# A change to a kernel

A Trainium2 kernel in raw Bass. Each change is traced through the code before it is run; then its result is given, and at the end why.

## The inputs

From the reference program:

~~~python
D_MODEL = 1024
BATCH = 1
SEQ = 512
DEPTH = 1
CHUNK = 64
Q_BLOCK = 128
EPS = 1e-6
DN_HEADS = 8
DN_DK = 128
DN_DV = 128
DN_CONV = 4
MLA_HEADS = 8
MLA_NOPE = 128
MLA_ROPE = 64
MLA_DV = 128
MLA_KV_RANK = 256
ROPE_THETA = 10000.0
D_FF = 2816
FFN_CONV = 3
DN_QK = DN_HEADS * DN_DK
DN_V = DN_HEADS * DN_DV
MLA_QD = MLA_HEADS * (MLA_NOPE + MLA_ROPE)
MLA_VD = MLA_HEADS * MLA_DV
IN_SPLITS = (DN_QK, DN_QK, DN_V, DN_V, DN_HEADS, DN_HEADS, MLA_QD, MLA_KV_RANK, MLA_ROPE, D_MODEL, D_MODEL)
D_IN = DN_QK * 2 + DN_V * 2 + DN_HEADS * 2 + MLA_QD + MLA_KV_RANK + MLA_ROPE + 2 * D_MODEL
PLE_DIM = 256
BRANCH_WIDTH = D_MODEL // 2
N_BRANCH = 4
SG_BLOCK = 128
SG_GROUPS = 4
SG_WIDTH = BRANCH_WIDTH
GLA_HEADS = 4
GLA_DK = 64
GLA_DV = BRANCH_WIDTH // GLA_HEADS
GLA_RANK = 16
GLA_TAU = 16.0
ATT_HEADS = 8
ATT_HD = BRANCH_WIDTH // ATT_HEADS
ATT_BAND = 9
MAX_REL = 256
REL_TABLE = CHUNK + MAX_REL
CONV_WIDTH = BRANCH_WIDTH
CONV_K = 31
D_FF_2 = 4 * D_MODEL
def setup_inputs(seed=0):
    out = dict(first_inputs(seed))
    for name, value in second_inputs(seed + 1).items():
        if name != "x":
            out[name + "_2"] = value
    return out
def setup_inputs(seed=0):
    import zlib
    import numpy as np
    out = dict(_drawn_inputs(seed))
    spreads = {}
    factors = {'norm1_w': 8.0,
     'dn_norm_w': 8.0,
     'mla_kv_norm_w': 8.0,
     'mla_w_uk': 3.143,
     'mla_q_norm_w': 8.0,
     'mla_k_norm_w': 8.0,
     'norm2_w': 7.398,
     'ffn_conv_b': 26.603,
     'sg_ln_g_2': 35.832,
     'sg_ln_b_2': 64.0,
     'gla_b_a_2': 16.563,
     'gla_norm_g_2': 31.984,
     'conv_dw_b_2': 70.896,
     'conv_ln_g_2': 200.0,
     'conv_ln_b_2': 200.0,
     'b_gate_2': 51.735,
     'norm3_g_2': 200.0,
     'b_ple_gate_2': 200.0,
     'norm1_g_2': 5.079,
     'sg_b_2': 25.296,
     'gla_w_a2_2': 4.927,
     'att_rel_bias_2': 31.533,
     'norm2_g_2': 8.0,
     'p_2': 8.0,
     'w_ple_gate_2': 8.0,
     'w_ple_2': 8.0}
    for name, (base, spread) in spreads.items():
        noise = np.random.default_rng([zlib.crc32(name.encode()), seed]).standard_normal(out[name].shape)
        drawn = base * np.exp(spread * noise) if base else spread * noise
        out[name] = __import__('jax').numpy.asarray(drawn.astype(out[name].dtype))
    for name, factor in factors.items():
        out[name] = (out[name] * factor).astype(out[name].dtype)
    return out
~~~

## The kernel

This version passes the check below. Parts that the changes do not touch are left out, as marked.

~~~python
from contextlib import ExitStack
import numpy as np
import concourse.bass as bass
from concourse import mybir
P = 128
S = 512
NT = 57
F32 = mybir.dt.float32
I32 = mybir.dt.int32
F32R = mybir.dt.float32r
ALU = mybir.AluOpType
ACT = mybir.ActivationFunctionType
# ... lines 13 to 16 left out
K_EPS, K_QB, K_INV, K_ONE, K_HPI, K_ZERO = 0, 1, 2, 3, 4, 5
# ... lines 18 to 32 left out
    for lv in range(6):
# ... lines 34 to 46 left out
class Queue:
    def __init__(self, sem):
        self.sem, self.n, self.items, self.seen = sem, 0, [], {}
# ... lines 50 to 54 left out
    def do(self, fn, after=(), sig=True):
# ... lines 56 to 58 left out
        self.items.append(("i", fn, self.sem if sig else None, 1))
        return (self.sem, self.n) if sig else None
    def dma(self, out, in_, ch, after=()):
        self.wait(after)
        ch.n += 16
        self.items.append(("i", lambda e: e.dma_start(out, in_), ch.sem, 16))
        return (ch.sem, ch.n)
# ... lines 66 to 73 left out
class Channel:
    def __init__(self, sem):
        self.sem, self.n = sem, 0
# ... lines 77 to 86 left out
        self.bufs, self.free, self.at = bufs, [None] * len(bufs), 0
        self.held = [False] * len(bufs)
    def get(self):
        n = len(self.bufs)
        i = next(j % n for j in range(self.at, self.at + n) if not self.held[j % n])
        self.at = i + 1
        self.held[i] = True
        return i, self.bufs[i], self.free[i]
    def put(self, i, tok):
        self.free[i] = tok
        self.held[i] = False
# ... lines 98 to 110 left out
def run(*gens):
    for g in gens:
        for _ in g:
            pass
# ... lines 115 to 134 left out
class Weights:
    def __init__(self, order, raw, chans, high, low, sp, ac, low_queue):
        self.order, self.seen = order, []
        self.raw, self.chans, self.high, self.low = Ring(raw), chans, Ring(high), low
        self.sp, self.ac, self.low_queue = sp, ac, low_queue
        self.loaded, self.parted, self.k = {}, {}, 0
        self.nd = self.ns = 0
    def load(self):
        split, kk, n, parts = self.order[self.nd]
        i, buf, fr = self.raw.get()
        v = buf[:, 0:kk * n].rearrange("p (k n) -> p k n", k=kk)
        for j, (src, off) in enumerate(parts):
            tok = self.sp.dma(v[:, :, off:off + src.shape[2]], src, self.chans[i], [fr] if j == 0 else ())
        self.loaded[self.nd] = (i, buf, v, tok)
        self.nd += 1
    def part(self):
        split, kk, n, parts = self.order[self.ns]
        if split:
            i, buf, v, tok = self.loaded.pop(self.ns)
            j, high, fr = self.high.get()
            low = self.low[j]
            m = kk * n
            t1 = self.ac.do(lambda e: e.activation(high[:, 0:m], buf[:, 0:m], ACT.Copy), [tok, fr])
            t2 = self.low_queue(self.ns).do(
                lambda e: e.tensor_tensor(low[:, 0:m], buf[:, 0:m], high[:, 0:m].bitcast(F32), ALU.subtract), [t1, fr])
            self.raw.put(i, t2)
# ... lines 161 to 166 stand in the diff
        self.seen.append((split, kk, n, parts))
        if self.order is None or len(self.order) <= k:
# ... lines 169 to 178 left out
def build(nc, D, out, order):
    ctx = ExitStack()
    with ctx:
        def sb(name, shape, dt=F32):
            return ctx.enter_context(nc.sbuf_tensor(name, shape, dt))
        def sem(name):
            return ctx.enter_context(nc.semaphore(name))
        CST = sb("cst", [P, NCONST])
        RAW = sb("wraw", [P, 3, 1024])
        WHI = sb("whi", [P, 3, 1024], F32R)
        WLO = sb("wlo", [P, 3, 1024], F32R)
        HHI = sb("hhi", [P, 8, S], F32R)
        HLO = sb("hlo", [P, 8, S], F32R)
# ... lines 192 to 194 left out
        MOD = sb("mod", [P, 64])
        SM = sb("small", [P, 512])
# ... lines 197 to 203 left out
        A = over("arena", 0, NT, F32)
# ... lines 205 to 211 left out
        PS = [ctx.enter_context(nc.psum_tensor(f"ps{i}", [P, S], F32)) for i in range(8)]
        pe, ve, ac, po, sp = (Queue(sem(f"s_{n}")) for n in ("pe", "ve", "ac", "po", "sp"))
        nch = [0]
        def channel():
            nch[0] += 1
            return Channel(sem(f"dma{nch[0]}"))
        ident = CST[:, C_ID:C_ID + P]
        ones = CST[:, C_ONE:C_ONE + P]
        def kcol(k, n=P):
            return CST[0:n, C_COL + k:C_COL + k + 1]
        PL = Ring([PS[i] for i in range(3)])
        PA = Ring([PS[i] for i in range(3, 8)])
        SR = Ring([SCR[:, i, :] for i in range(NSC)])
        low_share = [3]
        W = Weights(order, [RAW[:, i, :] for i in range(3)], [channel() for _ in range(3)],
                    [WHI[:, i, :] for i in range(3)], [WLO[:, i, :] for i in range(3)], sp, ac,
                    lambda k: po if k % low_share[0] == 0 else ve)
        HP = Pair([HHI[:, i, :] for i in range(8)], [HLO[:, i, :] for i in range(8)])
        def mm(o, l, r, start, stop, after=(), sig=False):
            return pe.do(lambda e: e.matmul(o, l, r, start=start, stop=stop), after, sig)
        def tr(o, i, after=(), sig=False, n=P):
            return pe.do(lambda e: e.transpose(o, i, CST[0:n, C_ID:C_ID + n]), after, sig)
        def act(o, i, f, after=(), bias=0.0, scale=1.0, accum=None):
            kw = {} if accum is None else {"accum_out": accum}
            return ac.do(lambda e: e.activation(o, i, f, bias=bias, scale=scale, **kw), after)
        def tt(q, o, a, b, op, after=()):
            return q.do(lambda e: e.tensor_tensor(o, a, b, op), after)
        def ts(q, o, a, s1, s2, op0, op1=None, after=()):
            if op1 is None:
                return q.do(lambda e: e.tensor_scalar(o, a, s1, None, op0), after)
            return q.do(lambda e: e.tensor_scalar(o, a, s1, s2, op0, op1), after)
        def stt(o, a, s, b, op0, op1, after=()):
            return ve.do(lambda e: e.scalar_tensor_tensor(out=o, in0=a, scalar=s, in1=b, op0=op0, op1=op1), after)
        def cp(q, o, i, after=()):
            return q.do(lambda e: e.tensor_copy(o, i), after)
        def ms(q, o, v, after=()):
            return q.do(lambda e: e.memset(o, v), after)
        def now():
            return [(q.sem, q.n) for q in (pe, ve, ac, po)]
        def split(pr, k, val, after, q):
            t1 = act(pr.hi[k], val, ACT.Copy, after)
            t2 = tt(q, pr.lo[k], val, pr.hi[k].bitcast(F32), ALU.subtract, [t1, after])
            pr.tok[k] = [t1, t2]
            return t2
        def rows(w, k0, kn, c0, n):
            return w[k0 * P:(k0 + kn) * P, c0:c0 + n].rearrange("(k p) n -> p k n", p=P)
        def mm3(o, wh, wl, xh, xl, start, stop, after=(), sig=False):
# ... lines 259 to 261 left out
        def slot_mm(bk, j, hv, lv, m, kk, k0, kn, X, after):
            for k in range(kk):
# ... lines 264 to 283 stand in the diff
            toks = [None] * 4
            for k0 in range(0, 8, 2):
                j, hv, lv, wt = W.get(True, 2, S, [(rows(w, k0, 2, c0, S), 0)])
                for b in range(4):
                    s = slice(b * P, (b + 1) * P)
                    for k in range(2):
                        kk = k0 + k
# ... lines 291 to 299 left out
        def rinv(srcs, dim, out_, ofree, bias=None, lhs=None):
            bi, bk, fr = PA.get()
            for n, (src, stok) in enumerate(srcs):
                si, sc, sf = SR.get()
                t = act(sc, src, ACT.Square, [stok, sf])
                l = ones if lhs is None or lhs[n] is None else lhs[n]
                t = mm(bk[:, :], l, sc, n == 0, n == len(srcs) - 1, [t, fr if n == 0 else None], sig=True)
                SR.put(si, t)
            t1 = act(out_, bk[:, :], ACT.Ln, [t, ofree], bias=kcol(K_EPS), scale=1.0 / dim)
            PA.put(bi, t1)
            return act(out_, out_, ACT.Exp, t1, scale=-0.5, bias=0.0 if bias is None else bias)
        class Squares:
            def __init__(self, tile, free):
                self.tile, self.tok, self.free = tile, None, free
            def add(self, src, after, q):
                if self.tok is None:
                    self.tok = act(self.tile, src, ACT.Square, [after, self.free])
                    return
                si, sc, sf = SR.get()
                t = act(sc, src, ACT.Square, [after, sf])
                self.tok = tt(q, self.tile, self.tile, sc, ALU.add, [t, self.tok])
                SR.put(si, self.tok)
            def rinv(self, dim, out_, ofree):
                bi, bk, fr = PA.get()
                t = mm(bk[:, :], ones, self.tile, True, True, [self.tok, fr], True)
                t1 = act(out_, bk[:, :], ACT.Ln, [t, ofree], bias=kcol(K_EPS), scale=1.0 / dim)
                PA.put(bi, t1)
# ... lines 327 to 332 stand in the diff
        chr_ = channel()
        ROW = [A[:, 16 + i, 0:P] for i in range(5)]
        colpos = {}
        at = [0, 0]
        t_rz = ms(po, A[:, 16:21, 0:P], 0.0)
        def vec(name, src, n, new=False):
            if new or at[1] + n > P:
                at[0] += 1
                at[1] = 0
            colpos[name] = (at[0], at[1])
            r = ROW[at[0]][at[1]:at[1] + n, :]
            at[1] += n
# ... lines 345 to 351 stand in the diff
        vec("dn", v2(D["dn_norm_w"]), 1)
        vec("kv", v2(D["mla_kv_norm_w"]), 2)
# ... lines 354 to 365 left out
        for nm in ("q", "k"):
            w = D[f"mla_{nm}_norm_w"]
            vec(nm + "n", w[:, 0:P], 1)
            g, r = at
            for hh in range(2):
                po.dma(ROW[g][r:r + 1, 64 * hh:64 * hh + 64], w[:, P:P + 64], chr_)
            colpos[nm + "r"] = (g, r)
            at[1] += 1
        vec("dnc", D["dn_conv_w"].rearrange("z j (k p) -> (z j k) p", p=P), 96, True)
# ... lines 375 to 380 stand in the diff
            t = tr(bk[:, i * P:(i + 1) * P], ROW[i], [t_rows, t_cst, t_rz], True)
        t_cols.append(cp(ve, COL[:, 0:4, :], bk[:, :].rearrange("p (a n) -> p a n", a=4), t))
        PA.put(bi, t_cols[-1])
        bi, bk, fr = PA.get()
        t = tr(bk[:, 0:P], ROW[4], (), True)
        t_cols.append(cp(ve, COL[:, 4, :], bk[:, 0:P], t))
        PA.put(bi, t_cols[-1])
        t_rowfree = t
        def col(name, j=0, n=P):
            g, r = colpos[name]
            return COL[0:n, g, r + j:r + j + 1]
# ... lines 392 to 400 stand in the diff
                i, buf, v, wt = W.get(False, 8, P, [(rows(D["w_ada"][0], 0, 8, part * 1024 + c * P, P), 0)])
                for k in range(8):
                    t = mm(bk[:, c:c + 1], v[:, k, :], SC[:, k:k + 1], k == 0, k == 7, [wt, fr, t_sc], sig=(k == 7))
# ... lines 404 to 409 stand in the diff
            PA.put(bi, t)
            if part in (1, 4):
# ... lines 412 to 455 stand in the diff
        def dn_evac(c):
            def f(m, bk, t):
                dst = A[:, c, :]
                si, sc, sf = SR.get()
                t0 = act(sc, bk[:, :], ACT.Copy, [t, sf, t_cols], scale=col("dnc", 3 * 24 + c))
                for j in (2, 1, 0):
                    s = 3 - j
                    t0 = stt(sc[:, s:S], bk[:, 0:S - s], col("dnc", j * 24 + c), sc[:, s:S], ALU.mult, ALU.add, t0)
                qkv_tok[c] = act(dst, sc, ACT.Silu, [t0, t_xfree])
# ... lines 465 to 494 stand in the diff
            t1 = act(tmp, tmp, ACT.Exp, t1)
            t1 = act(tmp, tmp, ACT.Ln, t1, bias=kcol(K_ONE, tmp.shape[0]))
# ... lines 497 to 504 left out
        TB, TG, TE, TD = (SM[:, 64 + 32 * i:96 + 32 * i] for i in range(4))
        EGL = SM[:, 192:256].rearrange("p (h n) -> p h n", h=8)
        bi, bk, fr = PA.get()
        for j, (src, tk) in enumerate(((BT, t_bt), (GC, t_gc), (DG, t_dg))):
# ... lines 509 to 512 left out
        t_td = act(TD, bk[:, 64:96], ACT.Exp, t)
        PA.put(bi, t_td)
        t_te = tt(ve, TE, TE, TB, ALU.mult, [t_te0, t_tb])
        def b4(x):
# ... lines 517 to 523 stand in the diff
            EG, Dm, Am, Xm, Xt, Bm = (A[:, 36 + 6 * w + i, :] for i in range(6))
            q, k, v = A[:, QB + h, :], A[:, KB + h, :], A[:, VB + h, :]
# ... lines 526 to 535 stand in the diff
            t_eg = act(EG, bk[:, :], ACT.Exp, [t, t_q])
            for b in range(4):
                t = ts(ve, b4(Dm)[:, b, :], bk[:, b * P:(b + 1) * P], TG[:, b * 8 + h:b * 8 + h + 1], 0.0,
# ... lines 539 to 544 stand in the diff
                t1 = mm(bk[:, s], k[:, s], k[:, s], True, True, [t_k, fr], True)
            t_a = tt(ve, Am, bk[:, :], Dm, ALU.mult, [t1, t_d, fr0])
# ... lines 547 to 562 left out
            yield
            def level(lv, after):
# ... lines 565 to 583 stand in the diff
                bi, bk, fr = PA.get()
                for b in range(4):
# ... lines 586 to 625 left out
        def prep_pairs():
            for h in range(0, 8, 2):
                yield from both(prep(h, 0), prep(h + 1, 1))
        ON = [A[:, 42 + h, :] for h in range(8)]
        QR = [A[:, 50 + j, :] for j in range(4)]
        CKV = [A[:, 54 + j, :] for j in range(2)]
        KR = A[:, 56, :]
        MQ = 4112
        MC = MQ + 1536
        MR = MC + 256
        GD = MR + 64
        qn_tok, qr_tok, ck_tok, kr_tok = [None] * 8, [None] * 4, [None] * 2, [None]
        def ck_evac(m, bk, t):
            ck_tok[m] = act(CKV[m], bk[:, :], ACT.Copy, t)
            return ck_tok[m]
# ... lines 641 to 656 stand in the diff
        O3 = A[:, QB:QB + 8, :]
        o_tok = []
        rec_end = []
        def recur():
# ... lines 661 to 703 left out
        def mla_proj():
            for j in range(4):
# ... lines 706 to 720 stand in the diff
        CS, SN = A[:, 21, :], A[:, 22, :]
        V3 = A[:, 8:16, :].rearrange("p (b a) n -> p b (a n)", b=4)
        PR = Ring([A[:, 24 + i, :] for i in range(2)])
# ... lines 724 to 740 left out
        si, sc, sf = SR.get()
# ... lines 742 to 760 left out
        def mla_norms():
# ... lines 762 to 783 left out
            for j in range(4):
# ... lines 785 to 791 left out
                squared = (ac.sem, ac.n)
# ... lines 793 to 867 left out
            yield
        def mla_heads():
# ... lines 870 to 884 stand in the diff
        GM = [A[:, i, :] for i in (38, 39, 40, 41, 29, 23, 21, 22)]
        mix_tok, gm_tok = [None] * 8, [None] * 8
        def ga_evac(m, bk, t):
            mix_tok[m] = act(MIX[m], bk[:, :], ACT.Sigmoid, [t, rec_end])
            return mix_tok[m]
        def gb_evac(m, bk, t):
# ... lines 891 to 895 left out
        def split_o():
            h_read = (pe.sem, pe.n)
# ... lines 898 to 901 left out
        def norms_then():
            yield from mla_norms()
# ... lines 904 to 916 stand in the diff
            split(OBP, k, ON[k], [ob_tok[k], att_end, HP.tok], po if k % 2 else ve)
        XR = [A[:, 42 + i, :] for i in range(8)]
        chr1 = channel()
        t = ac.dma(A[:, 42:50, :], D["xs1"].rearrange("k p n -> p k n"), chr1, [t_spill, OBP.tok])
        x_tok = [t] * 8
        def yb_evac(m, bk, t):
            t1 = tt(ve, GM[m], bk[:, :], GM[m], ALU.mult, [t, gm_tok[m]])
            t2 = tt(po, MIX[m], MIX[m], GM[m], ALU.add, [t1, mix_tok[m]])
# ... lines 925 to 931 stand in the diff
                sq_.add(XR[m], x_tok[m], po)
# ... lines 933 to 939 stand in the diff
        def ffn1():
            held = {}
            def ea(m, bk, t):
                si, sc, sf = SR.get()
                t0 = act(sc, bk[:, :], ACT.Identity, [t, sf], scale=col("fc", 2 * 22 + m), bias=col("fb", m))
                for s in (1, 2):
                    t0 = stt(sc[:, s:S], bk[:, 0:S - s], col("fc", (2 - s) * 22 + m), sc[:, s:S], ALU.mult, ALU.add, t0)
                held[m] = (si, sc, act(sc, sc, ACT.Gelu, t0))
                return t0
            def ev(m, bk, t):
                si, sc, tg = held.pop(m)
# ... lines 951 to 957 stand in the diff
        sq = Squares(A[:, 56, :], now())
        run(linear(D["ffn_w_down"][0], 22, 0, 1024, FP, res_evac(5, sq)))
# ... lines 960 to 962 left out
        t_spill = ac.dma(D["xs2"].rearrange("k p n -> p k n"), A[:, 42:50, :], chs2, [x_tok, now()])
        w2 = D["w_in_2"][0]
        SU, SV, GQ, GK, GV, GR, GA, AQ, AK, AV, CA, CG = 0, 512, 1024, 1280, 1536, 2048, 2560, 2576, 3088, 3600, 4112, 4624
        end3 = [end2, t_spill]
        y_tok = [[None] * 4 for _ in range(4)]
# ... lines 968 to 970 left out
        YAP = pair("ya", [(38, 4)], [(42, 4)])
        GLF = A[:, 8:13, :].rearrange("p a n -> p (a n)")
        GL = [GLF[:, 542 * i:542 * i + 542] for i in range(4)]
        YD = [A[:, 13 + i, :] for i in range(4)]
# ... lines 975 to 977 left out
        def cg_evac(m, bk, t):
            sig_[m] = act(GL[m][:, 30:542], bk[:, :], ACT.Sigmoid, [t, end3])
            return sig_[m]
        def ca_evac(m, bk, t):
# ... lines 982 to 988 stand in the diff
            for m in range(4):
                while gl_tok[m] is None:
# ... lines 991 to 1019 left out
        sv_tok = [None] * 4
        def su_evac(m, bk, t):
            y_tok[0][m] = act(YA[m], bk[:, :], ACT.Gelu_apprx_tanh, [t, end3])
# ... lines 1023 to 1029 stand in the diff
            t1 = act(st[:, 10:11], st[:, 9:10], ACT.Ln, t1, bias=kcol(K_EPS))
            t1 = act(st[:, 10:11], st[:, 10:11], ACT.Exp, t1, scale=-0.5)
# ... lines 1032 to 1038 stand in the diff
                t = tr(bk[:, g * P:(g + 1) * P], A[:, 29, g * P:(g + 1) * P], [t_sg, fr], True)
            t = cp(ve, A[:, 30, :], bk[:, :], [t, end3])
# ... lines 1041 to 1055 left out
        def merge(n, Y, first):
            for g in range(4):
# ... lines 1058 to 1062 left out
                def br(m, bk, t):
# ... lines 1064 to 1069 left out
                    mg_tok[m] = tt(po, MG[m], MG[m], sc, ALU.add, [t1, mg_tok[m]])
                    SR.put(si, mg_tok[m])
# ... lines 1072 to 1079 stand in the diff
        t = ms(po, EXT[:, 0:64], 0.0, end4)
        t1 = ac.dma(EXT[:, 64:384], D["att_rel_bias_2"][0], che, end4)
# ... lines 1082 to 1102 left out
        GQT = [A[:, 38 + i, :] for i in range(2)]
# ... lines 1104 to 1106 left out
        YB = [A[:, 51 + i, :] for i in range(4)]
        CUM = [A[:, 55 + i, :] for i in range(2)]
# ... lines 1109 to 1128 left out
        PR = Ring([A[:, 36 + i, :] for i in range(2)])
        PT = Ring([A[:, 13 + i, :] for i in range(4)])
        PR.free = [t_ext, t_ext]
# ... lines 1132 to 1179 left out
        KDZ = [A[:, 8 + 2 * r:10 + 2 * r, :].rearrange("p a (b d) -> p a b d", b=4) for r in range(2)]
        GS = A[:, 12, :].rearrange("p (h d) -> p h d", h=4)
        RM2 = A[:, 13, :]
        O2 = A[:, 25:29, :]
# ... lines 1184 to 1187 left out
        def gla():
# ... lines 1189 to 1223 left out
            for n in range(8):
# ... lines 1225 to 1237 left out
                for h in range(4):
                    o_free = mm(bk[:, h * 64:h * 64 + 64], GS[:, h, :], GQT[h // 2][:, n * 64:n * 64 + 64], True, True,
                                [fr, s_tok[h], gq_tok], True)
                t = act(O2[:, :, n * 64:n * 64 + 64], bk[:, 0:256].rearrange("p (h c) -> p h c", h=4), ACT.Copy,
                        [o_free, end5])
# ... lines 1243 to 1256 stand in the diff
        t = ac.dma(A[:, 42:50, :], D["xs2"].rearrange("k p n -> p k n"), chr2, [t_spill, now()])
        x_tok = [t] * 8
        run(merge(1, YDP, False))
        g_read = (pe.sem, pe.n)
        for k in range(8):
            split(HP, k, MG[k], [mg_tok[k], g_read], po if k % 2 else ve)
        def add_evac(sq_=None):
            def f(m, bk, t):
                x_tok[m] = tt(ve, XR[m], bk[:, :], XR[m], ALU.add, [t, x_tok[m]])
                if sq_:
                    sq_.add(XR[m], x_tok[m], po)
# ... lines 1268 to 1274 stand in the diff
              pair("fc", [(32, 8)], [(40, 2), (50, 6)])]
        f_read = [end6] * 3
        sq3 = Squares(A[:, 56, :], now())
        def up(p):
            X = F2[p % 3]
            def f2_evac(m, bk, t):
                si, sc, sf = SR.get()
                t1 = act(sc, bk[:, :], ACT.Relu, [t, sf])
# ... lines 1283 to 1289 stand in the diff
        run(up(0), up(1), down(0), up(2), down(1), up(3), down(2))
        chq = channel()
# ... lines 1292 to 1313 left out
        def pg_evac(m, bk, t):
            si, sc, sf = SR.get()
            t0 = act(sc, bk[:, :], ACT.Sigmoid, [t, sf], bias=col("bp", m))
            t1 = tt(ve, sc, sc, PG[m], ALU.mult, [t0, pg_tok[m]])
            x_tok[m] = tt(ve, XR[m], XR[m], sc, ALU.add, [t1, x_tok[m]])
# ... lines 1319 to 1325 stand in the diff
        FN = [A[:, i, :] for i in range(8)]
        f_tok = [stt(FN[k], XR[k], col("mf", k), ri, ALU.mult, ALU.mult, [t_r, x_tok[k], end9]) for k in range(8)]
# ... lines 1328 to 1341 left out
        sp.wait([t_out, t_spill, t_ext])
# ... lines 1343 to 1366 left out
def kernel(**inputs):
# ... lines 1368 to 1373 left out
    for name in _INS + ["consts"]:
        a = constants() if name == "consts" else _np.ascontiguousarray(inputs[name])
        arrays[f"in_{name}_dram"] = a
        args[name] = nc.dram_tensor(f"in_{name}_dram", a.shape, _mybir.dt.from_np(a.dtype), kind="ExternalInput").ap()
# ... lines 1378 to 1381 left out
    order = build(_bacc.Bacc("TRN2", target_bir_lowering=False, num_devices=1), args, out, None)
# ... lines 1383 to 1385 left out
~~~

## The check

Each version is built for the chip and then run in the instruction-level simulator with its race detector on. The run must end, and the outputs must be finite and agree with the reference within bounds. A version can fail by a data race, a semaphore race, a deadlock, NaN or inf, wrong values, a read of memory that it has not written, or a refusal by the build. The simulator fills memory that was never written with NaN and refuses most reads of bytes that still belong to an earlier tile.

## Change 1, to the kernel above

~~~diff
--- before.py
+++ after.py
@@ -161,6 +161,11 @@
             self.parted[self.ns] = (j, high[:, 0:m].rearrange("p (k n) -> p k n", k=kk),
                                     low[:, 0:m].rearrange("p (k n) -> p k n", k=kk), [t1, t2])
         self.ns += 1
+    def prime(self):
+        for _ in range(min(3, len(self.order or ()))):
+            self.load()
+        for _ in range(min(2, len(self.order or ()))):
+            self.part()
     def get(self, split, kk, n, parts):
         k = self.k
         self.k += 1
@@ -264,20 +269,37 @@
                 t = mm3(bk[:, :], hv[:, k, m:m + P], lv[:, k, m:m + P], X.hi[k0 + k], X.lo[k0 + k],
                         k0 + k == 0, k0 + k == kn - 1, [after, X.tok[k0 + k]], k == kk - 1)
             return t
-        def linear(w, kn, c0, ncol, X, evac, m0=0, r0=0, parts=None):
+        def linear(w, kn, c0, ncol, X, evac, m0=0, r0=0, parts=None, wide=1, fresh=False):
             per = min(256, 1024 // min(kn, 8))
-            for g in range(c0, c0 + ncol, per):
-                n = min(per, c0 + ncol - g)
-                banks = [PL.get() for _ in range(0, n, P)]
-                for k0 in range(0, kn, 8):
-                    kk = min(8, kn - k0)
-                    src = parts(g) if parts else [(rows(w, r0 + k0, kk, g, n), 0)]
-                    j, hv, lv, wt = W.get(True, kk, n, src)
-                    toks = [slot_mm(bk, j, hv, lv, m * P, kk, k0, kn, X, [wt, fr])
-                            for m, (bi, bk, fr) in enumerate(banks)]
-                    W.high.put(j, toks)
-                for m, (bi, bk, fr) in enumerate(banks):
-                    PL.put(bi, evac((g - c0) // P + m + m0, bk, toks[m]))
+            blocks = list(range(c0, c0 + ncol, per))
+            while blocks:
+                nb = 2 if fresh else wide
+                batch, blocks = blocks[:nb], blocks[nb:]
+                done = []
+                if fresh:
+                    fresh = False
+                    got = [W.get(True, kn, per, parts(g) if parts else [(rows(w, r0, kn, g, per), 0)]) for g in batch]
+                    banks = [PL.get() for _ in batch]
+                    for k in range(kn):
+                        toks = [slot_mm(bk, j, hv[:, k:k + 1], lv[:, k:k + 1], 0, 1, k, kn, X, [wt, fr])
+                                for (j, hv, lv, wt), (bi, bk, fr) in zip(got, banks)]
+                    for g, (j, hv, lv, wt), t in zip(batch, got, toks):
+                        W.high.put(j, t)
+                    done = [((g - c0) // P + m0, bi, bk, t) for g, (bi, bk, fr), t in zip(batch, banks, toks)]
+                    batch = []
+                for g in batch:
+                    n = min(per, c0 + ncol - g)
+                    banks = [PL.get() for _ in range(0, n, P)]
+                    for k0 in range(0, kn, 8):
+                        kk = min(8, kn - k0)
+                        src = parts(g) if parts else [(rows(w, r0 + k0, kk, g, n), 0)]
+                        j, hv, lv, wt = W.get(True, kk, n, src)
+                        toks = [slot_mm(bk, j, hv, lv, m * P, kk, k0, kn, X, [wt, fr])
+                                for m, (bi, bk, fr) in enumerate(banks)]
+                        W.high.put(j, toks)
+                    done += [((g - c0) // P + m + m0, bi, bk, toks[m]) for m, (bi, bk, fr) in enumerate(banks)]
+                for m, bi, bk, t in done:
+                    PL.put(bi, evac(m, bk, t))
                 yield
         def linear_tok(w, c0, X, evac):
             banks = [PA.get() for _ in range(4)]
@@ -327,6 +349,16 @@
                 return act(out_, out_, ACT.Exp, t1, scale=-0.5)
         ch0 = channel()
         t_cst = sp.dma(CST[:, :], D["consts"], ch0)
+        chc = channel()
+        CROW = A[0:8, 55, 0:P]
+        t_c = ac.dma(CROW, D["c"].rearrange("z (k p) -> (z k) p", p=P), chc)
+        ADA0 = [A[:, 21 + 16 * i:37 + 16 * i, :].rearrange("p (k a) n -> p k (a n)", k=8) for i in range(2)]
+        ada_in = []
+        for i in range(2):
+            cha0 = channel()
+            for k0 in (0, 4):
+                t = sp.dma(ADA0[i][:, k0:k0 + 4, :], rows(D["w_ada"][0], k0, 4, i * 1024, 1024), cha0)
+            ada_in.append(t)
         X0 = A[:, 0:8, :].rearrange("p (b a) n -> p b (a n)", b=4)
         chx = channel()
         t_x = ac.dma(X0, D["x"].rearrange("z (b p) d -> p (z b) d", p=P), chx)
@@ -345,7 +377,6 @@
             return po.dma(r, src, chr_, t_rz)
         def v2(x):
             return x.rearrange("z (k p) -> (z k) p", p=P)
-        vec("c", v2(D["c"]), 8)
         vec("b_ada", v2(D["b_ada"]), 48)
         vec("n1", v2(D["norm1_w"]), 8)
         vec("n2", v2(D["norm2_w"]), 8)
@@ -375,6 +406,25 @@
         vec("fc", D["ffn_conv_w"].rearrange("z j (k p) -> (z j k) p", p=P), 66, True)
         t_rows = vec("cw", D["conv_dw_w_2"].rearrange("z j (k p) -> (z j k) p", p=P), 124, True)
         assert at[0] == 4
+        SC = MOD[:, 48:56]
+        bi, bk, fr = PA.get()
+        t = tr(bk[:, 0:8], CROW, [t_c, t_cst], True, n=8)
+        t_sc = act(SC, bk[:, 0:8], ACT.Silu, t)
+        PA.put(bi, t_sc)
+        mod_tok = [None] * 6
+        XT = [A[:, 8 + i, :] for i in range(8)]
+        x_tok = [None] * 8
+        sq = Squares(A[:, 56, :], None)
+        for k in range(8):
+            bi, bk, fr = PA.get()
+            for b in range(4):
+                t = tr(bk[:, b * P:(b + 1) * P], X0[:, b, k * P:(k + 1) * P], [t_x, t_cst, fr], True)
+            x_tok[k] = cp(ve, XT[k], bk[:, :], t)
+            PA.put(bi, x_tok[k])
+            sq.add(XT[k], x_tok[k], po if k % 2 else ve)
+        t_x0free = t
+        chs1 = channel()
+        t_spill = ac.dma(D["xs1"].rearrange("k p n -> p k n"), A[:, 8:16, :], chs1, x_tok)
         t_cols = []
         bi, bk, fr = PA.get()
         for i in range(4):
@@ -392,9 +442,6 @@
         def cols(name, n):
             g, r = colpos[name]
             return COL[:, g, r:r + n]
-        SC = MOD[:, 48:56]
-        t_sc = act(SC, cols("c", 8), ACT.Silu, t_cols)
-        mod_tok = [None] * 6
         def ada(part):
             bi, bk, fr = PA.get()
             for c in range(8):
@@ -404,6 +451,9 @@
                 W.raw.put(i, t)
                 if c % 2 == 1 and c < 7:
                     yield
+            ada_end(part, bi, bk, t)
+            yield
+        def ada_end(part, bi, bk, t):
             o = MOD[:, part * 8:part * 8 + 8]
             g0, r0 = colpos["b_ada"]
             t = tt(ve, o, bk[:, 0:8], COL[:, g0, r0 + part * 8:r0 + part * 8 + 8], ALU.add, [t, t_cols])
@@ -412,44 +462,39 @@
                 nm = "n1" if part == 1 else "n2"
                 t = stt(o, o, 1.0, cols(nm, 8), ALU.add, ALU.mult, t)
             mod_tok[part] = t
-            yield
         def modcol(part, k):
             return MOD[:, part * 8 + k:part * 8 + k + 1]
-        XT = [A[:, 8 + i, :] for i in range(8)]
-        x_tok = [None] * 8
-        sq = Squares(A[:, 56, :], None)
-        for k in range(8):
-            bi, bk, fr = PA.get()
-            for b in range(4):
-                t = tr(bk[:, b * P:(b + 1) * P], X0[:, b, k * P:(k + 1) * P], [t_x, t_cst, fr], True)
-            x_tok[k] = cp(ve, XT[k], bk[:, :], t)
-            PA.put(bi, x_tok[k])
-            sq.add(XT[k], x_tok[k], po if k % 2 else ve)
-        t_x0free = t
-        chs1 = channel()
-        t_spill = ac.dma(D["xs1"].rearrange("k p n -> p k n"), A[:, 8:16, :], chs1, x_tok)
-        run(ada(0))
-        run(ada(1))
+        W.prime()
+        def ada_first(part):
+            bi, bk, fr = PA.get()
+            for c in range(8):
+                for k in range(8):
+                    t = mm(bk[:, c:c + 1], ADA0[part][:, k, c * P:(c + 1) * P], SC[:, k:k + 1], k == 0, k == 7,
+                           [ada_in[part], fr, t_sc], sig=(k == 7))
+            ada_end(part, bi, bk, t)
+        ada_first(0)
+        ada_first(1)
+        t_adafree = (pe.sem, pe.n)
         def normed(src, stok, sq_, dim, valf, pr, free):
             si, ri, sf = SR.get()
             t_r = sq_.rinv(dim, ri, sf)
             for k in range(len(src)):
                 s2, sc, sf2 = SR.get()
                 t = valf(k, sc, src[k], ri, [t_r, stok[k], sf2])
-                SR.put(s2, split(pr, k, sc, [t, free], po if k % 2 else ve))
+                SR.put(s2, split(pr, k, sc, [t, free], ve if k % 2 else po))
             SR.put(si, t)
         def modulated(shift, scale):
             def f(k, sc, src, ri, after):
-                t = tt(ve, sc, src, ri, ALU.mult, after)
-                return ts(ve, sc, sc, modcol(scale, k), modcol(shift, k), ALU.mult, ALU.add,
-                          after=[t, mod_tok[shift], mod_tok[scale]])
+                t = tt(po if k % 2 else ve, sc, src, ri, ALU.mult, after)
+                return act(sc, sc, ACT.Identity, [t, mod_tok[shift], mod_tok[scale]], bias=modcol(shift, k),
+                           scale=modcol(scale, k))
             return f
         def gained(name):
             def f(k, sc, src, ri, after):
                 return stt(sc, src, col(name, k), ri, ALU.mult, ALU.mult, after)
             return f
         normed(XT, x_tok, sq, 1024, modulated(0, 1), HP, None)
-        t_xfree = [(ve.sem, ve.n), t_spill, t_rowfree, t_x0free]
+        t_xfree = [(ve.sem, ve.n), t_spill, t_rowfree, t_x0free, t_adafree]
         w_in = D["w_in"][0]
         QB, KB, VB = 0, 8, 16
         qkv_tok = [None] * 24
@@ -465,30 +510,32 @@
                 SR.put(si, qkv_tok[c])
                 return t0
             return f
-        def qkv():
+        def qkv(*more):
             for h in range(8):
                 for b in range(3):
                     c = 8 * b + h
-                    yield from linear(w_in, 8, c * P, P, HP, dn_evac(c))
-        GC, BT, DG, RM, TMPA, TMPB = (A[0:8, 48 + i, :] for i in range(6))
+                    if c:
+                        yield from linear(w_in, 8, c * P, P, HP, dn_evac(c))
+                    if more and h >= 2:
+                        next(more[0], None)
+        GC, BT, DG, RM, TMPA, TMPB = (A[0:8, i, :] for i in (48, 49, 36, 37, 38, 39))
         chd = channel()
         t_alog = po.dma(SM[0:8, 0:1], D["dn_a_log"].rearrange("z (h o) -> (z h) o", o=1), chd)
         t_alog = po.dma(SM[0:8, 1:2], D["dn_dt_bias"].rearrange("z (h o) -> (z h) o", o=1), chd)
         t_ea = act(SM[0:8, 2:3], SM[0:8, 0:1], ACT.Exp, t_alog)
         t_ea = ts(ve, SM[0:8, 2:3], SM[0:8, 2:3], -1.0, None, ALU.mult, after=t_ea)
-        t_rm = ms(po, RM, 1.0)
+        t_rm = ms(po, RM, 1.0, t_adafree)
         t_rm = ms(po, RM.rearrange("p (n c) -> p n c", c=64)[:, :, 0:1], 0.0, t_rm)
         ab_tok = [None, None]
-        def ab_evac(j):
-            def f(m, bk, t):
-                if j:
-                    ab_tok[1] = act(BT, bk[0:8, :], ACT.Sigmoid, t)
-                else:
-                    ab_tok[0] = act(TMPA, bk[0:8, :], ACT.Identity, [t, t_alog], bias=SM[0:8, 1:2])
-                return ab_tok[j]
-            return f
-        run(linear(w_in, 8, 4096, P, HP, ab_evac(0)))
-        run(linear(w_in, 8, 4104, P, HP, ab_evac(1)))
+        def ab_evac(m, bk, t):
+            if m:
+                return dn_evac(0)(m, bk, t)
+            ab_tok[1] = act(BT, bk[32:40, :], ACT.Sigmoid, t)
+            ab_tok[0] = act(TMPA, bk[0:8, :], ACT.Identity, [t, t_alog], bias=SM[0:8, 1:2])
+            return ab_tok[0]
+        run(linear(w_in, 8, 0, 256, HP, ab_evac, fresh=True, parts=lambda g: (
+            [(rows(w_in, 0, 8, 4096, 32), 0), (rows(w_in, 0, 8, 4104, 96), 32)] if g == 0 else
+            [(rows(w_in, 0, 8, 0, P), 0)])))
         t_bt = ab_tok[1]
         def softplus(dst, x, tmp, xt):
             t1 = stt(tmp, x, -1.0, x, ALU.mult, ALU.min, xt)
@@ -517,7 +564,7 @@
             return x.rearrange("p (b c) -> p b c", b=4)
         KD = [b4(A[:, 24 + h, :]) for h in range(8)]
         AT_ = [b4(A[:, 32 + h // 2, 256 * (h % 2):256 * (h % 2) + 256]) for h in range(8)]
-        wk_free = [None] * 2
+        wk_free = [[t_te, t_td], None]
         prep_tok = [None] * 8
         prep_all = []
         def prep(h, w):
@@ -526,10 +573,18 @@
             while qkv_tok[16 + h] is None:
                 yield
             fr0 = wk_free[w]
-            r1 = rinv([(q, qkv_tok[h])], 1.0, EG, fr0, bias=kcol(K_QB))
-            t_q = tt(po, q, q, EG, ALU.mult, [r1, qkv_tok[h]])
-            r2 = rinv([(k, qkv_tok[8 + h])], 1.0, Dm, fr0)
-            t_k = tt(po, k, k, Dm, ALU.mult, [r2, qkv_tok[8 + h]])
+            s1 = act(EG, q, ACT.Square, [qkv_tok[h], fr0])
+            s2 = act(Dm, k, ACT.Square, [qkv_tok[8 + h], fr0])
+            yield
+            roots = []
+            for sq_t, w_, bias in ((s1, EG, kcol(K_QB)), (s2, Dm, 0.0)):
+                bi, bk, fr = PA.get()
+                t = mm(bk[:, :], ones, w_, True, True, [sq_t, fr], True)
+                t = act(w_, bk[:, :], ACT.Ln, t, bias=kcol(K_EPS))
+                PA.put(bi, t)
+                roots.append(act(w_, w_, ACT.Exp, t, scale=-0.5, bias=bias))
+            t_q = tt(po, q, q, EG, ALU.mult, [roots[0], qkv_tok[h]])
+            t_k = tt(ve, k, k, Dm, ALU.mult, [roots[1], qkv_tok[8 + h]])
             yield
             bi, bk, fr = PA.get()
             t = mm(bk[:, :], CST[0:8, C_SEL + h * P:C_SEL + h * P + P], GC, True, True, [t_gc, fr], True)
@@ -539,6 +594,7 @@
                        ALU.subtract, ALU.min, after=[t_eg, t_tb, t_k])
             PA.put(bi, t)
             t_d = act(Dm, Dm, ACT.Exp, t)
+            yield
             bi, bk, fr = PA.get()
             for b in range(4):
                 s = slice(b * P, (b + 1) * P)
@@ -565,19 +621,21 @@
                 return tt(po, b4(Bm), b4(Am), spread(CST[:, C_LV + lv * P:C_LV + lv * P + P], 1, 4), ALU.mult, after)
             t_b = level(0, [t_a, t_cst, fr0])
             t_xt = tt(ve, b4(Xt), spread(ident, 1, 4), b4(Bm), ALU.subtract, [t_b, fr0])
+            t_b = level(1, t_xt)
+            yield
             bi, bk, fr = PA.get()
             for b in range(4):
                 t = tr(bk[:, b * P:(b + 1) * P], b4(Xt)[:, b, :], [t_xt, fr], True)
             t_x_ = cp(ve, Xm, bk[:, :], [t, fr0])
             PA.put(bi, t_x_)
-            t_use, t_dm = t_xt, t_at
+            t_dm = t_at
             yield
             for lv in range(1, 6):
-                t_b = level(lv, t_use)
                 bi, bk, fr = PA.get()
                 for b in range(4):
                     t = mm(bk[:, b * P:(b + 1) * P], b4(Bm)[:, b, :], b4(Xm)[:, b, :], True, True, [t_b, t_x_, fr], True)
-                t_use = t
+                if lv < 5:
+                    t_b = level(lv + 1, t)
                 t_T = act(Dm, bk[:, :], ACT.Copy, [t, t_dm])
                 PA.put(bi, t_T)
                 yield
@@ -641,16 +699,24 @@
         def kr_evac(m, bk, t):
             kr_tok[0] = act(KR, bk[:, :], ACT.Copy, [t, t_xfree])
             return kr_tok[0]
+        def rope_evac(j):
+            def f(m, bk, t):
+                qr_tok[j] = act(QR[j], bk[:, :], ACT.Copy, [t, t_xfree])
+                return qr_tok[j]
+            return f
         def small_proj():
+            for j in range(4):
+                yield from linear(w_in, 8, 0, P, HP, rope_evac(j),
+                                  parts=lambda g: [(rows(w_in, 0, 8, MQ + (2 * j + e) * 192 + 128, 64), 64 * e)
+                                                   for e in range(2)])
             yield from linear(w_in, 8, MC, 256, HP, ck_evac)
             yield from linear(w_in, 8, 0, P, HP, kr_evac,
                               parts=lambda g: [(rows(w_in, 0, 8, MR, 64), 64 * e) for e in range(2)])
-            for p_ in (2, 3, 4, 5):
-                yield from ada(p_)
         def chain(*gens):
             for g in gens:
                 yield from g
-        weave(chain(qkv(), small_proj()), prep_pairs(), 24, 44)
+        more = chain(*(ada(p_) for p_ in (2, 3, 4, 5)))
+        weave(chain(qkv(more), small_proj(), more), prep_pairs(), 31, 100)
         ST = A[:, 36:38, :].rearrange("p a (h d) -> p (a h) d", d=P)
         VN = [A[:, 38 + 2 * r:40 + 2 * r, :].rearrange("p a (h d) -> p (a h) d", d=P) for r in range(2)]
         t_s0 = ms(po, A[:, 36:42, :], 0.0, [wk_free, prep_all])
@@ -706,15 +772,9 @@
                 def nope(m, bk, t):
                     qn_tok[2 * j + m] = act(ON[2 * j + m], bk[:, :], ACT.Copy, [t, prep_all])
                     return qn_tok[2 * j + m]
-                def rp(m, bk, t):
-                    qr_tok[j] = act(QR[j], bk[:, :], ACT.Copy, [t, prep_all])
-                    return qr_tok[j]
                 for e in range(2):
                     yield from linear(w_in, 8, MQ + (2 * j + e) * 192, P, HP, nope, m0=e)
-                yield from linear(w_in, 8, 0, P, HP, rp,
-                                  parts=lambda g: [(rows(w_in, 0, 8, MQ + (2 * j + e) * 192 + 128, 64), 64 * e)
-                                                   for e in range(2)])
-        weave(mla_proj(), recur(), 12, 16)
+        weave(mla_proj(), recur(), 8, 16)
         KN = [A[:, 16 + j, :] for j in range(2)]
         KZ = [A[:, 18 + j, :] for j in range(2)]
         KQ = A[:, 20, :]
@@ -870,15 +930,20 @@
             for h in range(0, 8, 2):
                 yield from both(mla_head(h), mla_head(h + 1))
         on_tok = [None] * 8
+        def o_norms():
+            for h in range(8):
+                o = A[:, QB + h, :]
+                si, ri, sf = SR.get()
+                t_r = rinv([(o, o_tok[-1])], 128, ri, sf)
+                on_tok[h] = tt(ve if h % 2 else po, o, o, ri, ALU.mult, [t_r, o_tok])
+                SR.put(si, on_tok[h])
+                if h % 2:
+                    yield
         def z_evac(m, bk, t):
             si, sc, sf = SR.get()
             tz = act(sc, bk[:, :], ACT.Silu, [t, sf])
             o = A[:, QB + m, :]
-            s2, ri, sf2 = SR.get()
-            t_r = rinv([(o, o_tok[-1])], 128, ri, sf2)
-            t1 = tt(ve, o, o, ri, ALU.mult, [t_r, o_tok])
-            SR.put(s2, t1)
-            on_tok[m] = stt(o, o, col("dn"), sc, ALU.mult, ALU.mult, [t1, tz])
+            on_tok[m] = stt(o, o, col("dn"), sc, ALU.mult, ALU.mult, [on_tok[m], tz])
             SR.put(si, on_tok[m])
             return tz
         MIX = [A[:, 30 + i, :] for i in range(8)]
@@ -904,13 +969,14 @@
             norms_done.append(1)
             yield from mla_heads()
         def beside():
-            yield from linear(w_in, 8, 3072, 1024, HP, z_evac)
-            yield from linear(w_in, 8, GD, 1024, HP, ga_evac)
+            yield from o_norms()
+            yield from linear(w_in, 8, 3072, 1024, HP, z_evac, wide=2)
+            yield from linear(w_in, 8, GD, 1024, HP, ga_evac, wide=2)
             assert norms_done
-            yield from linear(w_in, 8, GD + 1024, 1024, HP, gb_evac)
+            yield from linear(w_in, 8, GD + 1024, 1024, HP, gb_evac, wide=2)
             yield from split_o()
             yield from linear(D["w_out_dn"][0], 8, 0, 1024, HP, ya_evac)
-        weave(norms_then(), beside(), 60, 40)
+        weave(norms_then(), beside(), 48, 32)
         OBP = pair("ob", [(0, 8)], [(8, 8)])
         att_end = now()
         for k in range(8):
@@ -925,7 +991,7 @@
             mix_tok[m] = split(HP, m, MIX[m], [t2, ya_read], po if m % 2 else ve)
             return t1
         ya_read = (pe.sem, pe.n)
-        run(linear(D["w_out_mla"][0], 8, 0, 1024, OBP, yb_evac))
+        run(linear(D["w_out_mla"][0], 8, 0, 1024, OBP, yb_evac, fresh=True))
         def res_evac(part, sq_):
             def f(m, bk, t):
                 x_tok[m] = stt(XR[m], bk[:, :], modcol(part, m), XR[m], ALU.mult, ALU.add, [t, mod_tok[part], x_tok[m]])
@@ -933,7 +999,7 @@
                 return x_tok[m]
             return f
         sq = Squares(A[:, 56, :], now())
-        run(linear(D["w_o"][0], 8, 0, 1024, HP, res_evac(2, sq)))
+        run(linear(D["w_o"][0], 8, 0, 1024, HP, res_evac(2, sq), fresh=True))
         end1 = now()
         normed(XR, x_tok, sq, 1024, modulated(3, 4), HP, end1)
         FP = pair("ff", [(0, 22)], [(22, 20), (50, 2)])
@@ -951,7 +1017,10 @@
                 t1 = tt(ve, sc, bk[:, :], sc, ALU.mult, [t, tg])
                 SR.put(si, split(FP, m, sc, [t1, end1], po if m % 2 else ve))
                 return t1
-            for g in range(22):
+            up_ = D["ffn_w_up"][0]
+            yield from linear(up_, 8, 0, 256, HP, lambda m, bk, t: (ev if m else ea)(0, bk, t), fresh=True,
+                              parts=lambda g: [(rows(up_, 0, 8, 2816 if g else 0, P), 0)])
+            for g in range(1, 22):
                 yield from linear(D["ffn_w_up"][0], 8, g * P, P, HP, ea, m0=g)
                 yield from linear(D["ffn_w_up"][0], 8, 2816 + g * P, P, HP, ev, m0=g)
         run(ffn1())
@@ -982,7 +1051,9 @@
             gl_tok[m] = tt(ve, GL[m][:, 30:542], bk[:, :], GL[m][:, 30:542], ALU.mult, [t, sig_[m]])
             return gl_tok[m]
         def conv_proj():
-            for m in range(4):
+            yield from linear(w2, 8, 0, 256, HP, lambda m, bk, t: (ca_evac if m else cg_evac)(0, bk, t), fresh=True,
+                              parts=lambda g: [(rows(w2, 0, 8, CA if g else CG, P), 0)])
+            for m in range(1, 4):
                 yield from linear(w2, 8, CG + m * P, P, HP, cg_evac, m0=m)
                 yield from linear(w2, 8, CA + m * P, P, HP, ca_evac, m0=m)
         def conv():
@@ -1023,7 +1094,10 @@
             return y_tok[0][m]
         def sv_evac(b, bk, t):
             v = A[:, 25 + b, :]
-            t0 = act(v, bk[:, :], ACT.Gelu_apprx_tanh, [t, end3])
+            sv_tok[b] = act(v, bk[:, :], ACT.Gelu_apprx_tanh, [t, end3])
+            return sv_tok[b]
+        def sv_norm(b):
+            v, t0 = A[:, 25 + b, :], sv_tok[b]
             st = SM[:, 300 + 16 * b:316 + 16 * b]
             t1 = ve.do(lambda e: e.bn_stats(st[:, 0:6], v), [t0, end3])
             t1 = ve.do(lambda e: e.bn_aggr(st[:, 8:10], st[:, 0:6]), t1)
@@ -1032,7 +1106,10 @@
             t1 = ts(ve, v, v, st[:, 8:9], st[:, 10:11], ALU.subtract, ALU.mult, after=t1)
             t1 = tt(po, v, v, A[:, 31, :], ALU.mult, [t1, t_sg])
             sv_tok[b] = tt(po, v, v, A[:, 32, :], ALU.add, t1)
-            return t0
+        def sv_norms():
+            for b in range(4):
+                sv_norm(b)
+            yield
         def spatial():
             bi, bk, fr = PA.get()
             for g in range(4):
@@ -1072,8 +1149,8 @@
                     return t1
                 yield from linear(D["w_gate_2"][0, n], 8, g * 256, 256, HP, gate, m0=2 * g)
                 yield from linear(D["w_branch_2"][0, n], 4, g * 256, 256, Y, br, m0=2 * g)
-        weave(chain(conv_proj(), linear(w2, 8, SU, 512, HP, su_evac), linear_tok(w2, SV, HP, sv_evac), spatial(),
-                    merge(0, YAP, True)), conv(), 1, 1)
+        weave(chain(conv_proj(), linear_tok(w2, SV, HP, sv_evac), sv_norms(),
+                    linear(w2, 8, SU, 512, HP, su_evac), spatial(), merge(0, YAP, True)), conv(), 1, 1)
         end4 = now()
         EXT = A[0:8, 36:38, :].rearrange("p a n -> p (a n)")
         che = channel()
@@ -1243,14 +1320,21 @@
                 PA.put(bi, t)
                 go_tok.append(t)
                 yield
+            sq_tok = [act(CUM[h] if h < 2 else KDZ[h - 2].rearrange("p a b d -> p (a b d)")[:, 0:S], O2[:, h, :],
+                          ACT.Square, [go_tok, o_free]) for h in range(4)]
+            RI = [CUM[0], CUM[1]] + [KDZ[r].rearrange("p a b d -> p (a b d)")[:, 0:S] for r in range(2)]
+            yield
             for h in range(4):
-                si, ri, sf = SR.get()
-                t_r = rinv([(O2[:, h, :], go_tok)], 128, ri, sf)
-                t = stt(ri, O2[:, h, :], col("glag", h), ri, ALU.mult, ALU.mult, t_r)
-                t = tt(po, YB[h], YB[h], ri, ALU.mult, [t, y_tok[1][h]])
-                SR.put(si, t)
+                bi, bk, fr = PA.get()
+                t = mm(bk[:, :], ones, RI[h], True, True, [sq_tok[h], fr], True)
+                t = act(RI[h], bk[:, :], ACT.Ln, t, bias=kcol(K_EPS), scale=1.0 / 128)
+                PA.put(bi, t)
+                t = act(RI[h], RI[h], ACT.Exp, t, scale=-0.5)
+                t = stt(RI[h], O2[:, h, :], col("glag", h), RI[h], ALU.mult, ALU.mult, t)
+                t = tt(po, YB[h], YB[h], RI[h], ALU.mult, [t, y_tok[1][h]])
                 split(YDP, h, YB[h], [t, end5], ve)
-                yield
+                if h % 2:
+                    yield
         weave(merge(2, YCP, False), gla(), 12, 24)
         XR = [A[:, 42 + i, :] for i in range(8)]
         chr2 = channel()
@@ -1268,7 +1352,7 @@
                 return x_tok[m]
             return f
         sq = Squares(A[:, 56, :], now())
-        run(linear(D["w_out_2"][0], 8, 0, 1024, HP, add_evac(sq)))
+        run(linear(D["w_out_2"][0], 8, 0, 1024, HP, add_evac(sq), fresh=True))
         end6 = now()
         normed(XR, x_tok, sq, 1024, gained("m2"), HP, end6)
         F2 = [pair("fa", [(0, 8)], [(8, 8)]), pair("fb", [(16, 8)], [(24, 8)]),
@@ -1283,7 +1367,7 @@
                 t2 = tt(ve if m % 2 else po, sc, sc, sc, ALU.mult, t1)
                 SR.put(si, split(X, m, sc, [t2, f_read[p % 3]], po if m % 2 else ve))
                 return t1
-            yield from linear(D["w_ff1_2"][0], 8, p * 1024, 1024, HP, f2_evac)
+            yield from linear(D["w_ff1_2"][0], 8, p * 1024, 1024, HP, f2_evac, fresh=p == 0)
         def down(p):
             yield from linear(D["w_ff2_2"][0], 8, 0, 1024, F2[p % 3], add_evac(sq3 if p == 3 else None), r0=8 * p)
             f_read[p % 3] = (pe.sem, pe.n)
@@ -1319,7 +1403,7 @@
             SR.put(si, x_tok[m])
             sq4.add(XR[m], x_tok[m], po)
             return t0
-        run(linear(D["w_ple_gate_2"][0], 8, 0, 1024, HP, pg_evac))
+        run(linear(D["w_ple_gate_2"][0], 8, 0, 1024, HP, pg_evac, fresh=True))
         si, ri, sf = SR.get()
         t_r = sq4.rinv(1024, ri, sf)
         end9 = now()
~~~

### Trace

1. The hunks in order.
- `Weights.prime`: up to three loads and two parts; RAW, WHI, WLO rings.
- `linear`: `wide` and `fresh`; PL banks, high ring.
- Start: `CROW` = A[0:8, 55], `ADA0` = A slots 21-36 and 37-52, channels chc and cha0.
- `vec("c")` removed.
- SC and the XT transposes, each taking a PA bank, are moved ahead of the COL transposes.
- `ada` split, `ada_first` added, `t_adafree` added to `t_xfree`.
- `modulated` and `normed` change engines.
- a/b projection merged with q chunk 0; DG, RM, TMPA, TMPB move to slots 36-39; `wk_free[0]` set.
- `prep` roots and levels reordered; rope projections moved into `small_proj`; weave counts.
- `o_norms`; `wide=2`; `fresh=True` in several places; `sv_norms`; GLA tail in CUM and KDZ.

2. `prime`. Three raw slots are loaded, then two parts hold high slots 0 and 1 and release split raw slots. With `order` None both ranges are empty. The look-ahead lines of `get` are left out, so the exact high count in `fresh` cannot be formed: two live blocks plus one parted ahead makes 3 of 3. No fault is shown.

3. `fresh` in `linear`. For kn=8, `per` = min(256, 1024//8) = 128. Blocks of a 256-column call are [0, 128]; both are fetched and two of three PL banks taken. For k=0, 3 and 7, `slot_mm` gets one k-slice with k0=k, so start is true only at k=0 and stop only at k=7. The two groups sit in different banks, so one group's start does not clear the other's bits. Done indices are 0 and 1; later batches have one block and continue at 2. `W.high.put(j, t)` carries the k=7 token. `wide=2` holds two PL banks, all put before the yield. Closed by `PL.put(bi, evac(m, bk, t))`.

4. `CROW` and SC. The DMA fills 8 rows by 128 of slot 55; `tr(bk[:, 0:8], CROW, [t_c, t_cst], True, n=8)` uses an 8x8 identity and yields 128x8. It omits `fr`, but this is the first `PA.get()`, whose free entry is None. `t_sc` waits on it and frees bank index 0. Closed.

5. PA banks after the move. PA has five entries, PS[3] to PS[7], handed out in rotation. By hand: SC takes 0; XT k=0 takes 1, k=1 takes 2, k=2 takes 3, k=3 takes 4, k=4 takes 0, k=5 takes 1, k=6 takes 2, k=7 takes 3. Each loop trip frees its bank with `PA.put(bi, x_tok[k])`, the vector copy that reads it. The next user is `t_cols`: its `PA.get()` gives index 4 with `fr` = x_tok[3]. Does its transpose wait for that?

6. The line is `t = tr(bk[:, i * P:(i + 1) * P], ROW[i], [t_rows, t_cst, t_rz], True)`. `fr` is absent. Before the change this was the first PA use, so nothing was owed. Could PE have observed x_tok[3] earlier? Its XT waits are: k=4 on `t_sc` (index 0), k=5 on x_tok[0], k=6 on x_tok[1], k=7 on x_tok[2]. The highest vector count seen is x_tok[2]. `t_rz` is a gpsimd memset emitted before the loop; `t_rows` is the completion of a DMA issued from po before the loop's `sq.add` work on po; `t_cst` is an sp DMA. None depends on the copy of k=3. `t_spill` waits on all x_tok, but on the scalar queue and PE does not wait on it.

7. So PE may write PS[7] columns 0-511 while VectorE is still reading PS[7] in `cp(ve, XT[3], bk[:, :], t)`. Both touch all four quadrants of one bank. The Trainium skill's PSUM page says that the chip neither arbitrates nor stalls, and that a TensorE write against a VectorE read of the same bank and quadrant is a collision. The slow row DMAs may separate them in time, but no semaphore does.

8. The second COL transpose, `t = tr(bk[:, 0:P], ROW[4], (), True)`, takes index 0 with `fr` = x_tok[4], with an empty wait list. PE has still seen only x_tok[2]; the preceding `cp` into COL is on ve but PE does not wait for it. The same missing edge occurs again on PS[3].

9. ADA0 reuse. XT, ROW and the Squares tile are slots 8-15, 16-20 and 56, outside 21-52. `ada_first` waits `ada_in[part]`, the last token of a dedicated channel with both halves on it. RM at 37 waits `t_adafree`; dn_evac waits `t_xfree`, which includes it. TMPA and BT are written after later PE tokens. Closed.

10. XT reads now on po for odd k. `t_xfree` names only `(ve.sem, ve.n)`. At k=7 the multiply is on po, then the Identity activation, then the hi copy, then the ve subtract. That final ve count carries the po read of k=7, and po's strict FIFO carries k=1, 3, 5. Closed by `ve if k % 2 else po`.

11. a/b merge. Parts put columns 4096-4127 at 0-31 and 4104-4199 at 32-127, width 128. Rows 32-39 of the bank are columns 4104-4111, the former second projection. Start partition 32 is a quadrant start. m=1 goes to `dn_evac(0)`, and `qkv` skips c=0. Values match.

12. Work slots. DG, RM, TMPA and TMPB lie in window 0 (36-41). `wk_free[0]` = `[t_te, t_td]`, and `t_td` follows the transposes of GC, BT and DG. QR at 50-53 no longer meets them. In `prep`, the Ln write over EG or Dm waits the matmul that read it, and `level(lv + 1, t)` rewrites Bm only after its matmuls. Closed.

13. GLA tail. Squares go to CUM and KDZ after `[go_tok, o_free]`, both PE-derived; each RI is read by the ones matmul before Ln overwrites it. Full accessor lists are partly left out; no fault is shown.

14. Ranking. The step 6 pair is met first and the missing edge holds on every schedule, with step 8 right behind. A race detector that follows semaphore order should report the PE write of the COL transposes against the vector copy of XT[3]. The residual doubt is whether the detector demands actual overlap in time, since the row DMAs could delay PE past the copies. The forecast is a data race on a PSUM bank.

Verdict before the run: it fails with a data race (chance of passing: 13 in 100).

### Result

The version failed with a data race.

~~~text
PsumBankConflict: PSUM bank conflict (core 0): PE WRITE(ps7) and the earlier DVE READ(ps7) both use PSUM bank 7, partitions 0-31, and nothing orders them: the earlier instruction is DVE instruction #5 and engine PE is only synchronized with DVE instructions through #3.
Prior Instruction I-4545 : DVE TensorCopy wait:S[s_pe]>=17 out=[dt.float32@arena_set+5632:[[29184, 128], [1, 512]]] in=[dt.float32@ps7_set:[[512, 128], [1, 512]]]  update:S[s_ve]++1
Current Instruction I-7710 :  PE Matmult wait:S[s_po]>=1 out=[dt.float32@ps7_set:[[512, 128], [1, 128]]] in=[dt.float32@cst_set:[[2768, 128], [1, 128]], dt.float32@arena_set+8192:[[29184, 128], [1, 128]]] start_tensor_calc=True stop_tensor_calc=True is_transpose=True tile_size=(128, 128) tile_position=(0, 0)  update:S[s_pe]++1
~~~

## Trying a fix

Steps 6 and 7 found this: DVE instruction #5 is x_tok[3], x_tok[2] is #3, and ps7 is index 4 of `PA`. I-7710 waits only s_po>=1, likely `t_rz`. Both COL transposes must wait for `fr`; step 8's ps3 slip is mended too.

~~~diff
--- before.py
+++ after.py
@@ -429,9 +429,9 @@
         bi, bk, fr = PA.get()
         for i in range(4):
-            t = tr(bk[:, i * P:(i + 1) * P], ROW[i], [t_rows, t_cst, t_rz], True)
+            t = tr(bk[:, i * P:(i + 1) * P], ROW[i], [t_rows, t_cst, t_rz, fr], True)
         t_cols.append(cp(ve, COL[:, 0:4, :], bk[:, :].rearrange("p (a n) -> p a n", a=4), t))
         PA.put(bi, t_cols[-1])
         bi, bk, fr = PA.get()
-        t = tr(bk[:, 0:P], ROW[4], (), True)
+        t = tr(bk[:, 0:P], ROW[4], [fr], True)
         t_cols.append(cp(ve, COL[:, 4, :], bk[:, 0:P], t))
         PA.put(bi, t_cols[-1])
~~~

Each COL transpose now waits for the vector copy that last read its bank, x_tok[3] for ps7 and x_tok[4] for ps3. Both copies are queued earlier and depend only on earlier transposes, so the waits form no cycle and take no space. The remaining risk is a second fault that the early stop hid: the work slots in `prep`, the GLA tail in `CUM` and `KDZ`, or left-out readers. The printed waits there look complete, so a pass is likelier than not. Chance of passing: 76 in 100.

The patched version passed the check.

The run confirms that `fr` in both `tr` calls satisfies the checker; the patched version was not run on a chip. The patch cures the fault and gives up only PE's freedom to run ahead of the two copies. "I-7710 waits only s_po>=1" fits the one wait that the message prints on that instruction; its line also passes `t_rows` and `t_cst`, so PE may have taken other waits before it, but by the message none that reaches DVE instruction #5. "depend only on earlier transposes" forgets the k=2 square add queued ahead on DVE. No run tested the second `fr` alone.

## Why change 1 failed

The deciding rule is that two engines on one PSUM bank and quadrant need an order; the message and the Trainium skill's PSUM page both rest on it. The page calls the collision a hardware error that is not arbitrated, so a chip is exposed. Before the change these lines took the first two PA banks, both with a free token of None. Whether the row DMAs would keep the accesses apart in time is not run.

The trace in hindsight. The forecast was right, and steps 5 and 6 decided it.

One side step contains a false sentence. Step 10 says "`t_xfree` names only `(ve.sem, ve.n)`"; it also lists `t_spill`, `t_rowfree`, `t_x0free` and `t_adafree`. Its conclusion stands through the ve subtract of k=7. Step 13's "both PE-derived" is loose: `o_free` is a PE matmul token, while `go_tok` collects the ScalarE copies into O2, each of which waits for such a matmul.

Steps 2, 12 and 13 lean partly on left-out lines. The result settles step 14's doubt: the checker objects that "nothing orders them". Step 8's second missing edge is real in the code, and the patched version supplies it.

To carry over. When a change moves users of a rotating PSUM ring ahead of existing ones, recount the rotation and check that the first PE write after every later `PA.get()` is ordered after the last use that its `fr` stands for, by waiting for `fr` or through a wait that PE has already made, especially where `fr` was once None.
